# A change to a kernel

A Trainium2 kernel in raw Bass. Each change is traced through the code before it is run; then its result is given, and at the end why.

## The inputs

From the reference program:

~~~python
D_MODEL = 1024
BATCH = 1
SEQ = 512
DEPTH = 1
D_PLE = 256
RWKV_WIDTH = D_MODEL // 2
RWKV_HEAD = 64
RWKV_HEADS = RWKV_WIDTH // RWKV_HEAD
DECAY_LORA = 64
AAA_LORA = 64
GATE_LORA = 128
GN_EPS = RWKV_HEAD * 1e-5
DIFF_WIDTH = D_MODEL // 2
DIFF_HEADS = 4
DIFF_HEAD_DIM = DIFF_WIDTH // DIFF_HEADS // 2
SUBLN_EPS = 1e-5
Q_BLOCK = 128
D_FF = 4 * D_MODEL
NORM_EPS = 1e-6
RWKV_COLS = 3 * RWKV_WIDTH + DECAY_LORA + AAA_LORA + GATE_LORA
ATTN_COLS = 3 * DIFF_WIDTH
GATE_COLS = 2 * D_MODEL
IN_COLS = RWKV_COLS + ATTN_COLS + GATE_COLS
PLE_DIM = 256
EPS = 1e-6
GLA_HEADS = 4
GLA_DK = D_MODEL // 2 // GLA_HEADS
GLA_DV = D_MODEL // GLA_HEADS
GLA_RANK = 16
GLA_TAU = 16.0
GLA_CHUNK = 64
GLA_QK_W = GLA_HEADS * GLA_DK
GLA_V_W = GLA_HEADS * GLA_DV
ATT_GROUPS = ((128, 1), (512, 4), (2048, 16))
ATT_HEADS_PER_GROUP = 4
ATT_HEAD_DIM = 128
N_ATT_GROUPS = len(ATT_GROUPS)
N_ATT_HEADS = N_ATT_GROUPS * ATT_HEADS_PER_GROUP
ATT_W = ATT_HEADS_PER_GROUP * ATT_HEAD_DIM
def setup_inputs(seed=0):
    out = dict(first_inputs(seed))
    for name, value in second_inputs(seed + 1).items():
        if name != "x":
            out[name + "_2"] = value
    return out
def setup_inputs(seed=0):
    import zlib
    import numpy as np
    out = dict(_drawn_inputs(seed))
    spreads = {}
    factors = {'rwkv_w2': 8.0,
     'rwkv_a0': 3.804,
     'rwkv_a2': 4.272,
     'rwkv_k_k': 6.357,
     'rwkv_k_a': 3.326,
     'rwkv_lnx_w': 3.485,
     'rwkv_lnx_b': 8.0,
     'lam_k1': 2.745,
     'lam_k2': 4.305,
     'norm_ple_g': 7.851,
     'ln1_2': 4.016,
     'b_a_2': 3.345,
     'gla_gn_2': 22.068,
     'ln2_2': 12.078,
     'ln3_2': 200.0,
     'ln_f_2': 22.675,
     'p_2': 8.0,
     'w_pp_2': 8.0,
     'w_pg_2': 8.0,
     'rel_bias_2': 6.071}
    for name, (base, spread) in spreads.items():
        noise = np.random.default_rng([zlib.crc32(name.encode()), seed]).standard_normal(out[name].shape)
        drawn = base * np.exp(spread * noise) if base else spread * noise
        out[name] = jnp.asarray(drawn.astype(out[name].dtype))
    for name, factor in factors.items():
        out[name] = (out[name] * factor).astype(out[name].dtype)
    return out
~~~

## The kernel

This version passes the check below. Parts that the changes do not touch are left out, as marked.

~~~python
import math
from contextlib import ExitStack
import numpy as np
import concourse.bass as bass
from concourse import mybir
F32 = mybir.dt.float32
F32R = mybir.dt.float32r
ALU = mybir.AluOpType
ACT = mybir.ActivationFunctionType
AX_X = mybir.AxisListType.X
P = 128
SEQ = 512
TT = SEQ // P
D = 1024
DT = D // P
RW = 512
RT = RW // P
# ... lines 18 to 21 left out
FF_T = 4 * D // P
FF_H = FF_T // 2
NRW = 14
NRAW = 10
RING = 4
BANKS = 8
# ... lines 28 to 35 stand in the diff
PLE_BEFORE_SUM = 5
NORM_EPS = 1e-6
DECAY = math.exp(-0.5)
LAMBDA_INIT = 0.8 - 0.6 * math.exp(0.0)
DILS = (1, 4, 16)
# ... lines 41 to 43 left out
NWORK = 49
NSLAB = NWORK + 16 + 4 * RING
# ... lines 46 to 55 left out
CON = {}
# ... lines 57 to 67 left out
def block_starts():
    at, out = 0, {}
# ... lines 70 to 74 left out
BS = block_starts()
def job_order():
# ... lines 77 to 107 left out
    for m in range(0, DT, 2):
        j += [("gt", m), ("gt", m + 1)]
        j += [("og", m), ("og", m + 1), ("at", m), ("at", m + 1)]
    j += tail_jobs(2)
    return j
def both(*name):
    return [(*name, g) for g in range(2)]
def chunk_jobs():
    j = [("tr", 3, 0)] + both("LT", 0) + both("T0", 0)
    for t in range(TT):
        for n in range(1, LAST + 1):
            j += both("X", t, n) + beside(t, n)
# ... lines 120 to 126 stand in the diff
        return {1: both("M", 0) + [("tr", 0, 0)], 2: both("mv", 0) + [("tr", 1, 0)], 3: [("tr", 2, 0), ("tr", 3, 1)],
                4: [("tr", 3, 2), ("tr", 3, 3)], 5: both("LT", 1)}[n]
    s = t - 1
    return {1: both("w", s), 2: both("gh", s), 3: both("rr", s) + both("yl", s), 4: both("M", t) + [("tr", 0, t)],
            5: both("mv", t) + [("tr", 1, t), ("tr", 2, t)] + (both("LT", t + 1) if t < TT - 1 else [])}[n]
def behind(t, n):
    s = t - 1
    if n < LAST:
        c = {3: 2 * s, 4: 2 * s + 1}.get(n, 0)
        return both("st", c) if t and c else []
    j = both("yf", s) if t else []
# ... lines 138 to 144 stand in the diff
    return [("v2", g, e, t) for g in VALUE_GROUPS for e in range(2) for t in range(TT)]
def head_jobs(h):
    return [(name, g, h) for g in range(3) for name in ("q2", "k2")]
def beside_units():
# ... lines 149 to 177 left out
def attention_jobs(units, names, comps, filler):
    s, t, o = names
    j = []
    for i in range(len(units) + LAG + 1):
# ... lines 182 to 184 left out
        if LAG <= i < len(units) + LAG:
            j += [(t, *units[i - LAG])]
        if i > LAG:
            j += [(o, *units[i - LAG - 1])]
    return j
def weight_block(job):
    name, *at = job
    if name in ("rw", "hk", "hq", "hr", "gg"):
        return BS[{"rw": "rwkv", "gg": "gates2"}.get(name, name)] + at[0]
    if name == "qk":
        return BS["qk0"] + at[0] if at[0] < 2 else BS["qk1"] + at[0] - 2
# ... lines 196 to 202 stand in the diff
    if name in ("q2", "k2"):
        return BS["att_qk"] + 6 * at[1] + 2 * at[0] + ("q2", "k2").index(name)
    if name == "v2":
        return BS["att_v"] + 4 * VALUE_GROUPS.index(at[0]) + 2 * at[1]
    if name in ("wo", "f1", "f2", "pp", "pg"):
        blk = "" if at[0] == 1 else "2"
        if name in ("f1", "f2"):
            start = BS[("ff1" if name == "f1" else "ff2") + ("b" if at[1] else "") + ("_2" if blk else "")]
            return start + at[2] * (1 if name == "f1" else 2)
        return BS[{"wo": "out", "pp": "ple", "pg": "gate"}[name] + blk] + (at[1] // 4 if name == "pp" else at[1])
    return None
# ... lines 214 to 222 stand in the diff
        latest = latest if first is None else first
        begun[job] = latest
    ctx = ExitStack()
    with ctx:
# ... lines 227 to 229 left out
        def sem(name):
            if name not in named:
                named[name] = ctx.enter_context(nc.semaphore(name))
            return named[name]
# ... lines 234 to 242 left out
        h_hi = at_tile("h_hi", NWORK, [P, DT, SEQ], F32R)
        h_lo = at_tile("h_lo", NWORK + DT, [P, DT, SEQ], F32R)
        ring = at_tile("ring", NWORK + 16, [P, RING, 8, P])
        ring_lo = at_tile("ring_lo", NWORK + 16, [P, RING, 8, P], F32R)
        ring_hi = at_tile("ring_hi", NWORK + 16 + 2 * RING, [P, RING, 8, P], F32R)
# ... lines 248 to 260 left out
        bank_full = [sem(f"bank_full{b}") for b in range(BANKS)]
        bank_drained = [sem(f"bank_drained{b}") for b in range(BANKS)]
        ring_full = [sem(f"ring_full{s}") for s in range(RING)]
        ring_used = sem("ring_used")
        act_step = sem("act_step")
        dve_step = sem("dve_step")
        def bank(job):
            return psum[place[job][0]]
        def nth(*job):
            return place[job][0]
        def computed(*job):
            b, use = place[job]
            return bank_full[b], use + 1
        def is_drained(*job):
            b, use = place[job]
            return bank_drained[b], use + 1
        def blocks_to(*job):
            return min(begun[job] + RING, BS["end"])
        def V(name, i=0):
            a = VEC[name][0] + i
            return vec[:, a:a + 1]
# ... lines 282 to 287 left out
        def W(i):
            return work[:, i, :] if i < NWORK else hf[:, i - NWORK, :]
# ... lines 290 to 300 left out
        R0, K0, V0, A0, KK0, SIG0, CUM0, BO0 = 0, 4, 8, 12, 16, 20, 24, 28
# ... lines 302 to 308 left out
        Y0, G0 = 0, 39
# ... lines 310 to 334 left out
        OA_HI, OATT = 4, 24
# ... lines 336 to 359 left out
        def gate_home(job):
            return x[:, job[1], :] if job[0] == "ga" else W(GB0 + job[1])
# ... lines 362 to 367 left out
        units1 = [(hh, b) for hh in range(4) for b in range(TT)]
# ... lines 369 to 372 left out
        def _(sp):
            def load(slot, index, used=None):
                if used is not None:
                    sp.wait_ge(ring_used, used)
                sp.dma_start(ring[:, slot, :, :].rearrange("p k n -> p (k n)"),
                             stream[index, :, :]).then_inc(ring_full[slot], 16)
# ... lines 379 to 385 left out
            with sp.Fori(1, turns + 1) as turn:
                for s in range(RING):
                    sp.wait_ge(ring_used, turn * RING + (s - RING + 1))
# ... lines 389 to 452 left out
        def _(pe):
            state = {"next": 0, "release": 0, "used": 0}
            def take(*job):
                assert order[state["next"]] == job, (order[state["next"]], job)
                state["next"] += 1
                b, use = place[job]
                if use:
                    pe.wait_ge(bank_drained[b], use)
                return psum[b]
            def finish(ins, *job):
                return ins.then_inc(bank_full[place[job][0]], 1)
            def have(index):
                pe.wait_ge(sem("split_lo"), index + 1)
            def mm(out, lhsT, rhs, start, stop, last=False):
                ins = pe.matmul(out, lhsT, rhs, start=start, stop=stop, skip_group_check=True)
                if state["release"] and not last:
                    state["release"] -= 1
                    ins.then_inc(ring_used, 1)
                return ins
            def done_with(n):
                state["release"] += n
            def project(job, rhs, k0=0, kn=8):
                index = weight_block(job)
# ... lines 476 to 482 left out
                for k in range(kn):
                    ins = mm(out[:, :], ring_hi[:, s, k0 + k, :], rhs(k, 1), False, k == kn - 1, k == kn - 1)
                ins.then_inc(bank_full[nth(*job)], 1)
# ... lines 486 to 494 left out
            def project_tokens(name, e, t, hi=lambda k: h_hi[:, k, :], lo=lambda k: h_lo[:, k, :]):
                at = weight_block((*name, e, t))
# ... lines 497 to 500 left out
                for k in range(8):
                    for n, (xp, wp) in enumerate(((hi, ring_hi), (hi, ring_lo), (lo, ring_hi))):
                        last = k == 7 and n == 2
                        ins = mm(out[:, 0:2 * P].rearrange("p (b n) -> p b n", b=2), xp(k)[:, t * P:(t + 1) * P],
                                 wp[:, s0:s0 + 2, k, :], k == 0 and n == 0, last, last)
                ins.then_inc(bank_full[nth(*name, e, t)], 1)
                if t == TT - 1:
                    done_with(2)
            def squares(n):
# ... lines 510 to 514 left out
                pe.matmul(out[:, :], ONES, nr[:, 0 if n == 4 else 1, :], start=True, stop=True,
                          skip_group_check=True).then_inc(bank_full[nth("ss", n)], 1)
            def project_together(jobs, hi, lo, hi_ready, lo_ready):
# ... lines 518 to 526 left out
                for n, (job, out) in enumerate(zip(jobs, outs)):
                    for k in range(8):
                        if n == 0:
                            pe.wait_ge(sem(lo_ready), k + 1)
                        ins = mm(out[:, :], ring_hi[:, weight_block(job) % RING, k, :], lo(k), False, k == 7, k == 7)
                    ins.then_inc(bank_full[nth(*job)], 1)
# ... lines 533 to 535 left out
            def single(job, pairs, cols=SEQ, parts=P):
                for i, (out, lhsT, rhs, start, stop) in enumerate(pairs):
                    ins = mm(out, lhsT, rhs, start, stop, i == len(pairs) - 1)
                ins.then_inc(bank_full[nth(*job)], 1)
# ... lines 540 to 588 left out
            def turn1(i, hh, b):
                pe.wait_ge(sem("attn1"), i + 1)
                out = take("t", hh, b)
                for kt in range(b + 1):
                    ins = pe.transpose(out[:, kt * P:(kt + 1) * P],
                                       W(probs_tile(i, 0))[:, kt * P:(kt + 1) * P], ident)
                ins.then_inc(bank_full[nth("t", hh, b)], 1)
            def values1(i, hh, b):
                pe.wait_ge(*is_drained("t", hh, b))
                out = take("o", hh, b)
# ... lines 599 to 604 stand in the diff
                    scores1(*units1[i])
                if i in GATE_STEPS:
                    project(GATES[GATE_STEPS.index(i)], hk)
                    done_with(1)
# ... lines 609 to 614 stand in the diff
                out = take("tr", q, t)
                for m in range(RT):
                    ins = pe.transpose(out[:, m * P:(m + 1) * P],
                                       work[:, FEAT[q] + m, t * P:(t + 1) * P], ident)
                ins.then_inc(bank_full[nth("tr", q, t)], 1)
            def gate_third(job, part):
                out = bank(job) if part else take(*job)
                s = weight_block(job) % RING
                if part == 0:
                    have(weight_block(job))
                if part < 2:
                    for k in range(4 * part, 4 * part + 4):
                        mm(out[:, :], ring_hi[:, s, k, :], h_hi[:, k, :], k == 0, False)
                        mm(out[:, :], ring_lo[:, s, k, :], h_hi[:, k, :], False, False)
                else:
                    for k in range(8):
                        ins = mm(out[:, :], ring_hi[:, s, k, :], h_lo[:, k, :], False, k == 7, k == 7)
                    ins.then_inc(bank_full[nth(*job)], 1)
# ... lines 633 to 639 left out
            def side_by_side(jobs, steps):
                end = {which: n for n, (which, *_) in enumerate(steps)}
                for n, (which, out, lhsT, rhs, start, stop) in enumerate(steps):
                    ins = mm(out, lhsT, rhs, start, stop, n == end[which])
                    if n == end[which]:
                        ins.then_inc(bank_full[nth(*jobs[which])], 1)
            CORNERS = ((0, 0), (1, 1), (0, 1), (1, 0))
            DIAGONAL = ((0, 0), (1, 1)), ((1, 0), (0, 1))
            def products(name, t, lq, rq):
                jobs = both(name, t)
                outs = [take(*job) for job in jobs]
                side_by_side(jobs, [(g, outs[g][rows(c), m * CH:(m + 1) * CH], cell(lq, g, m, 2 * t + c),
                                     cell(rq, g, m, 2 * t + c), True, True) for m in range(4) for g, c in CORNERS])
            def times(jobs, left, right):
                outs = [take(*job) for job in jobs]
                side_by_side(jobs, [(g, outs[g][rows(c), m * CH:(m + 1) * CH], left(g, m)[rows(c), :],
# ... lines 656 to 668 stand in the diff
                    pe.wait_ge(sem("TT0"), t + 1)
                else:
                    for g in range(2):
                        pe.wait_ge(*is_drained("TT", t, n - 1, g))
                turned = TTB[t % 2]
                if n < LAST:
                    times(both("T", t, n), lambda g, m: turned[:, g, m, :], lambda g, m: XB[:, g, m, :])
                times(both("TT", t, n), lambda g, m: XB[:, g, m, :], lambda g, m: turned[:, g, m, :])
            def masked_values(t):
# ... lines 678 to 680 left out
                times(both("mv", t), lambda g, m: MB[:, g, m, :], lambda g, m: head(tok(3, t), m, g))
            def solved(t):
                pe.wait_ge(*is_drained("tr", 0, t))
                for g in range(2):
                    pe.wait_ge(*is_drained("mv", t, g))
                    pe.wait_ge(*is_drained("TT", t, LAST, g))
# ... lines 687 to 713 left out
            def readers(t):
                for g in range(2):
                    pe.wait_ge(*is_drained("Qb", t, g))
# ... lines 717 to 730 left out
            def next_state(c):
                pe.wait_ge(*is_drained("gh", c // 2, c % 2))
                if c > 1:
                    pe.wait_ge(sem("state"), 2 * (c - 1))
# ... lines 735 to 739 left out
            def from_states(t):
                for c in range(2):
                    pe.wait_ge(*is_drained("rr", t, c))
                    pe.wait_ge(*is_drained("gh", t, c))
                if t:
                    pe.wait_ge(sem("state"), 4 * t)
# ... lines 746 to 754 left out
            for t in range(TT):
# ... lines 756 to 795 left out
                    products("LT", t + 1, A0, KK0)
                wider(t, 5)
                if t:
                    from_states(s)
                if t < TT - 1:
# ... lines 801 to 806 stand in the diff
            gate_third(MIDGATE, 1)
            readers(TT - 1)
            gate_third(MIDGATE, 2)
            next_state(2 * TT - 2)
            pe.wait_ge(sem("sgd"), 1)
            for m in range(RT):
                out = take("lg", m)
                single(("lg", m), [(out[:, :], g2_sb[:, m * P:(m + 1) * P], SGD, True, True)])
# ... lines 815 to 827 left out
            for m in range(RT):
                pe.wait_ge(sem("sq_y"), m + 1)
# ... lines 830 to 834 left out
            for m in range(DT):
                oa = (lambda k: R(OA_HI + k), lambda k: R(Y0 + k))
# ... lines 837 to 843 left out
            def tail(blk):
# ... lines 845 to 855 left out
                for half in range(2):
# ... lines 857 to 862 left out
                    for m in range(DT):
                        job = ("f2", blk, half, m)
                        index = weight_block(job)
                        out = take(*job)
                        for b in range(2):
                            have(index + b)
                            s = (index + b) % RING
                            for k in range(8):
# ... lines 871 to 875 left out
                                last = kk == FF_H - 1
                                ins = mm(out[:, :], ring_hi[:, s, k, :], R(FF_H + kk), False, last, last)
                            done_with(1)
                        ins.then_inc(bank_full[nth(*job)], 1)
# ... lines 880 to 921 left out
            for t in range(TT):
                out = take("kt", t)
                for m in range(4):
                    ins = pe.transpose(out[:, m * P:(m + 1) * P], work[:, HK0 + m, t * P:(t + 1) * P], ident)
                ins.then_inc(bank_full[nth("kt", t)], 1)
# ... lines 927 to 979 left out
            def scores2(h, t):
# ... lines 981 to 985 left out
                for g in (1, 2):
                    at = near + far * (g - 1)
# ... lines 988 to 990 left out
            def turn2(i, h, t):
# ... lines 992 to 997 left out
                for g in (1, 2):
                    at = near + far * (g - 1)
                    ins = pe.transpose(out[0:far, (1 + g) * P:(2 + g) * P], probs[:, at:at + far], ident)
# ... lines 1001 to 1047 left out
        def _(act):
            count = {"step": 0, "split": 0}
# ... lines 1050 to 1053 left out
            def tick():
                count["step"] += 1
                return 1
            def f(out, in_, func, **kw):
                return nc.scalar.activation(out, in_, func, **kw)
# ... lines 1059 to 1101 left out
            f(vx[:, ELAM:ELAM + 2], bank(("lam",))[:, 0:2], ACT.Exp).then_inc(bank_drained[place[("lam",)][0]], 1)
            act.wait_ge(sem("shift_zero"), 2)
            for i in range(NRW):
# ... lines 1105 to 1110 left out
                f(shift_slot(i)[:, 1:513], W(homes[i]) if i < NRAW else bank(("rw", i))[:, :], ACT.Copy,
                  scale=V("rwkv_mu", i)).then_inc(sem("mu_part"), 1)
# ... lines 1113 to 1124 left out
            for m in range(RT):
                split_hi(blocks_to("lw", m))
                act.wait_ge(*computed("lw", m))
                f(W(SIG0 + m), bank(("lw", m))[:, :], ACT.Sigmoid, bias=V("rwkv_w0", m)).then_inc(bank_drained[nth("lw", m)], 1)
            for m in range(RT):
                split_hi(blocks_to("la", m))
                act.wait_ge(*computed("la", m))
                f(W(A0 + m), bank(("la", m))[:, :], ACT.Sigmoid, bias=V("rwkv_a0", m)).then_inc(bank_drained[nth("la", m)], 1)
            split_hi(blocks_to("rw", 13))
            act.wait_ge(*is_drained("rw", 13))
            f(SGD, W(GD), ACT.Sigmoid).then_inc(sem("sgd"), 1)
            for m in range(RT):
                f(W(BO0 + m), W(K0 + m), ACT.Square, scale=V("rwkv_k_k", m)).then_inc(sem("sqk"), 1)
# ... lines 1138 to 1143 left out
            for m in range(RT):
                split_hi(blocks_to("kn", m))
                act.wait_ge(*is_drained("kn", m))
                f(W(BO0 + m), W(BO0 + m), ACT.Ln).then_inc(act_step, tick())
            act.wait_ge(act_step, count["step"])
            for m in range(RT):
                f(W(BO0 + m), W(BO0 + m), ACT.Exp, scale=-0.5).then_inc(sem("inverse_k"), 1)
            for m in range(RT):
                split_hi(blocks_to("kn", m))
                act.wait_ge(sem("before"), m + 1)
# ... lines 1154 to 1221 left out
            def open_gate(i):
                job = GATES[i]
                act.wait_ge(*is_drained(*job))
                f(gate_home(job), gate_home(job), ACT.Sigmoid).then_inc(sem("gates"), 1)
# ... lines 1226 to 1228 left out
            def gate(job):
                split_hi(blocks_to(*job))
                act.wait_ge(*computed(*job))
                f(gate_home(job), bank(job)[:, :], ACT.Sigmoid).then_inc(bank_drained[nth(*job)], 1)
            copy_tile(3, 0)
            for t in range(TT):
# ... lines 1235 to 1259 left out
                        copy_half(MVB[:, g, :, :], "mv", t, g)
                    copy_tile(1, t)
                    copy_tile(2, t)
                copy_wider(t, 5)
# ... lines 1264 to 1269 stand in the diff
            copy_solved(TT - 1)
            copy_local(TT - 1)
            gate(MIDGATE)
            for m in range(RT):
                split_hi(blocks_to("lg", m))
                act.wait_ge(*computed("lg", m))
                f(W(G0 + m), bank(("lg", m))[:, :], ACT.Copy).then_inc(bank_drained[nth("lg", m)], 1)
            inverse_roots(lambda n: W(TMP + n), [("sl", n) for n in range(4)], P, 1, "root_sub")
            for m in range(RT):
                split_hi(blocks_to("mu", m))
                act.wait_ge(*is_drained("mu", m))
                act.wait_ge(sem("ob"), m + 1)
                f(W(TMP + m), W(Y0 + m), ACT.Square).then_inc(sem("sq_y"), 1)
# ... lines 1283 to 1296 stand in the diff
                act.wait_ge(sem("merged1"), m + 1)
                high_part(R(MERGED_HI + m), W(MERGED + m), "merged_hi1")
            def copy_rel(g):
                split_hi(blocks_to("rel", g))
                act.wait_ge(*computed("rel", g))
                f(work[0:12, 40 + g, 0:RELW], bank(("rel", g))[0:12, 0:RELW], ACT.Copy).then_inc(bank_drained[nth("rel", g)], 1)
            def tail(blk):
# ... lines 1304 to 1345 left out
                for m in range(DT):
                    split_hi(blocks_to("pg", blk, m if m >= TOGETHER else 0))
                    act.wait_ge(*is_drained("pg", blk, m))
                    f(W(8 + m % 4), W(8 + m % 4), ACT.Sigmoid).then_inc(sem(f"ple_gate{blk}"), 1)
# ... lines 1350 to 1375 left out
            for m in range(RT):
# ... lines 1377 to 1379 left out
                act.wait_ge(act_step, count["step"])
            for m in range(RT):
                f(W(CUMB + m), W(CUMB + m), ACT.Exp, scale=-1.0).then_inc(act_step, tick())
                act.wait_ge(act_step, count["step"])
# ... lines 1384 to 1428 left out
            def gla_gates(first, end):
                for i in range(first, end):
# ... lines 1431 to 1434 left out
                    f(W(TMP + i % 4), W(SILU + i), ACT.Sigmoid).then_inc(sem("sig_r"), 1)
# ... lines 1436 to 1495 left out
        def _(dve):
            count = {"step": 0, "split": 0}
            v = nc.vector
            def tick():
                count["step"] += 1
                return 1
            def split_lo(upto):
                for n in range(count["split"], upto):
                    dve.wait_ge(sem("split_hi"), n + 1)
                    v.tensor_tensor(ring_lo[:, n % RING, :, :], ring[:, n % RING, :, :], ring_hi[:, n % RING, :, :],
                                    ALU.subtract).then_inc(sem("split_lo"), 1)
                count["split"] = max(count["split"], upto)
# ... lines 1508 to 1579 left out
            def mix(i):
                dve.wait_ge(sem("mu_part"), i + 1)
                src = W(homes[i]) if i < NRAW else bank(("rw", i))[:, :]
                ins = v.scalar_tensor_tensor(out=W(homes[i]), in0=src, scalar=vx[:, OMU + i:OMU + i + 1],
# ... lines 1584 to 1614 left out
                v.tensor_tensor(W(SIG0 + m), W(CUM0 + m), W(SIG0 + m), ALU.subtract).then_inc(sem("before"), 1)
# ... lines 1616 to 1623 left out
            for m in range(RT):
                split_lo(weight_block(("qk", 2 + m)) + 2)
                dve.wait_ge(sem("inverse_k"), m + 1)
                v.tensor_tensor(W(KK0 + m), W(KK0 + m), W(BO0 + m), ALU.mult).then_inc(dve_step, tick())
                dve.wait_ge(dve_step, count["step"])
                split_lo(blocks_to("la", m))
                dve.wait_ge(*is_drained("la", m))
                v.tensor_scalar(W(BO0 + m), W(A0 + m), V("rwkv_k_a", m), vx[:, OKA + m:OKA + m + 1],
                                           ALU.mult, ALU.add).then_inc(dve_step, tick())
                dve.wait_ge(dve_step, count["step"])
                v.tensor_tensor(W(K0 + m), W(K0 + m), W(BO0 + m), ALU.mult).then_inc(dve_step, tick())
                dve.wait_ge(dve_step, count["step"])
# ... lines 1636 to 1642 left out
            dve.wait_ge(dve_step, count["step"])
            for m in range(RT):
                split_lo(blocks_to("bo", m))
                dve.wait_ge(*computed("bo", m))
                v.tensor_tensor(W(BO0 + m), bank(("bo", m))[:, :], W(V0 + m), ALU.mult).then_inc(bank_drained[nth("bo", m)], 1)
# ... lines 1648 to 1654 left out
            def mask1(i, hh, b):
                n = (b + 1) * P
                for c in range(2):
# ... lines 1658 to 1661 left out
                    if i >= 3 and c == 0:
                        split_lo(blocks_to("t", *units1[i - 3]))
                        dve.wait_ge(*computed("t", *units1[i - 3]))
                    ins = v.tensor_tensor_reduce(t, bank(("s", hh, b, c))[:, 0:n], bias[:, hh, SEQ - n:SEQ], 1.0, -3e38,
                                                 ALU.add, ALU.max, s[:, 0:1])
                    ins.then_inc(bank_drained[nth("s", hh, b, c)], 1)
# ... lines 1668 to 1670 left out
            def mix1(i, hh, b):
# ... lines 1672 to 1677 left out
                dve.wait_ge(dve_step, count["step"])
                v.tensor_scalar(t0, t0, s0[:, 3:4], None, ALU.mult).then_inc(dve_step, tick())
                v.tensor_scalar(s1[:, 4:5], s1[:, 3:4], vx[:, NLAM:NLAM + 1], None, ALU.mult).then_inc(dve_step, tick())
                dve.wait_ge(dve_step, count["step"])
                v.scalar_tensor_tensor(out=t0, in0=t1, scalar=s1[:, 4:5], in1=t0, op0=ALU.mult, op1=ALU.add).then_inc(sem("attn1"), 1)
# ... lines 1683 to 1697 left out
            def lower(t):
                for g in range(2):
                    masked(LTB[:, g, :, :], mask64("before"), "LT", t, g)
                for g in range(2):
                    dve.wait_ge(*is_drained("LT", t, g))
                    v.tensor_tensor(LTB[:, g, :, :], LTB[:, g, :, :], mask64("ident64"), ALU.add).then_inc(dve_step, tick())
                dve.wait_ge(dve_step, count["step"])
# ... lines 1705 to 1715 left out
            def chunk_updates(t):
                for c in range(2):
                    ch = 2 * t + c
                    split_lo(blocks_to("gh", t, c))
                    dve.wait_ge(*computed("gh", t, c))
                    o = grp(bank(("gh", t, c))[:, :])
                    v.tensor_tensor(work[:, KK0:KK0 + 4, ch * CH:(ch + 1) * CH], o[:, :, 0:HN],
                                             C("ident64").unsqueeze(1).broadcast_to([P, 4, HN]), ALU.add).then_inc(dve_step, tick())
                    v.tensor_tensor(work[:, A0:A0 + 4, ch * CH:(ch + 1) * CH], o[:, :, HN:P],
                                          pc[:, :, ch:ch + 1].broadcast_to([P, 4, HN]), ALU.mult).then_inc(bank_drained[nth("gh", t, c)], 1)
            def readers(t):
                for c in range(2):
                    ch = 2 * t + c
                    split_lo(blocks_to("rr", t, c))
                    dve.wait_ge(*computed("rr", t, c))
                    r = work[:, R0:R0 + 4, ch * CH:(ch + 1) * CH]
                    v.tensor_tensor(r, quarter(bank(("rr", t, c))), r, ALU.add).then_inc(bank_drained[nth("rr", t, c)], 1)
            def next_state(c):
                for g in range(2):
# ... lines 1735 to 1737 left out
                    ins = v.tensor_tensor(cells(K0, g, c),
                                          bank(("st", c, g))[r, 0:4 * HN].rearrange("p (m n) -> p m n", m=4),
                                          pc[r, :, c:c + 1].broadcast_to([64, 4, HN]), ALU.mult)
                    ins.then_inc(bank_drained[nth("st", c, g)], 1)
                for g in range(2):
                    dve.wait_ge(*is_drained("st", c, g))
                    v.tensor_tensor(cells(K0, g, c), cells(K0, g, c), cells(A0, g, c), ALU.add).then_inc(sem("state"), 1)
            def outputs(t):
                for g in range(2):
                    r = slice(64 * g, 64 * g + 64)
                    for c in range(2):
                        split_lo(blocks_to("yl", t, c))
                        dve.wait_ge(*is_drained("yl", t, c))
# ... lines 1751 to 1753 left out
                    if t == 0:
                        v.tensor_copy(work[r, Y0:Y0 + 4, 0:CH], grp(W(YL))[r, :, 0:CH]).then_inc(dve_step, tick())
                    v.tensor_tensor(work[r, Y0:Y0 + 4, t * P + lo:(t + 1) * P],
                                    grp(bank(("yf", t, g))[:, :])[r, :, lo:P], grp(W(YL))[r, :, lo:P],
                                    ALU.add).then_inc(bank_drained[nth("yf", t, g)], 1)
# ... lines 1759 to 1792 left out
                dve.wait_ge(sem("root_sub"), hh + 1)
                v.scalar_tensor_tensor(out=W(OB[hh]), in0=W(OB[hh]), scalar=vx[:, G08:G08 + 1], in1=W(TMP + hh),
                                            op0=ALU.mult, op1=ALU.mult).then_inc(sem("ob"), 1)
            for m in range(RT):
                split_lo(blocks_to("mu", m))
# ... lines 1798 to 1813 stand in the diff
                dve.wait_ge(sem("oa_hi"), m + 1)
                low_part(R(Y0 + m), W(Y0 + m), R(OA_HI + m), "oa_lo")
            for hh in range(4):
                dve.wait_ge(sem("ob_hi"), hh + 1)
                low_part(R(OB[hh]), W(OB[hh]), R(BO0 + hh), "ob_lo")
            def merge(blk, m, a, gate_a, b, gate_b, temp):
# ... lines 1820 to 1829 left out
                v.tensor_tensor(W(MERGED + m), temp[m % 2], temp[2 + m % 2], ALU.add).then_inc(sem(f"merged{blk}"), 1)
# ... lines 1831 to 1834 left out
            dve.wait_ge(sem("gates"), len(GATE_STEPS))
# ... lines 1836 to 1845 left out
            def tail(blk):
                n0 = 1 if blk == 1 else 5
                for m in range(DT):
# ... lines 1849 to 1851 left out
                    v.tensor_tensor(xt(m), bank(("wo", blk, m))[:, :], xt(m), ALU.add).then_inc(bank_drained[nth("wo", blk, m)], 1)
# ... lines 1853 to 1858 left out
                for half in range(2):
# ... lines 1860 to 1876 left out
                    for m in range(DT):
# ... lines 1878 to 1881 left out
                        v.tensor_tensor(xt(m), xt(m), W(32 + m % 2), ALU.add).then_inc(sem(f"x2_{blk}"), 1)
# ... lines 1883 to 1888 left out
                for m in range(DT + 1):
# ... lines 1890 to 1893 left out
                    if m:
# ... lines 1895 to 1897 left out
                        dve.wait_ge(dve_step, count["step"])
                        v.tensor_tensor(xt(m - 1), xt(m - 1), W(m - 1), ALU.add).then_inc(sem(f"x3_{blk}"), 1)
# ... lines 1900 to 1927 left out
            for m in range(RT):
                split_lo(blocks_to("z", m))
                dve.wait_ge(*computed("z", m))
                v.tensor_scalar(W(Z0 + m), bank(("z", m))[:, :], V("b_a_2", m), None, ALU.add).then_inc(bank_drained[nth("z", m)], 1)
# ... lines 1932 to 1936 left out
            for m in range(RT):
# ... lines 1938 to 1940 left out
                dve.wait_ge(dve_step, count["step"])
                v.tensor_tensor_scan(W(CUMB + m), keep[:, :], W(Z0 + m), 0.0, ALU.mult, ALU.add).then_inc(sem("cum2"), 1)
# ... lines 1943 to 1951 left out
            for m in range(RT):
# ... lines 1953 to 1962 left out
                dve.wait_ge(dve_step, count["step"])
# ... lines 1964 to 1972 left out
            dve.wait_ge(dve_step, count["step"])
            def gla_update(c):
                for hh in range(2):
# ... lines 1976 to 1982 left out
                    for e in range(2):
# ... lines 1984 to 1986 left out
                        ins = v.scalar_tensor_tensor(out=new, in0=old, scalar=dc[:, m, c:c + 1],
                                                     in1=bank(("up", c, hh))[:, 256 * e:256 * e + 256],
                                                     op0=ALU.mult, op1=ALU.add)
                        ins.then_inc(bank_drained[nth("up", c, hh)], 1) if e else ins.then_inc(dve_step, tick())
# ... lines 1991 to 2019 left out
            def gla_normed(m):
                dve.wait_ge(sem("root_g"), m + 1)
                for i in (2 * m, 2 * m + 1):
                    v.scalar_tensor_tensor(out=W(OG + i), in0=W(OG + i), scalar=V("gla_gn_2", i),
                                                      in1=W(ROOT_G + m), op0=ALU.mult, op1=ALU.mult).then_inc(dve_step, tick())
                    dve.wait_ge(dve_step, count["step"])
# ... lines 2026 to 2034 left out
            def mask2(i, h, t):
# ... lines 2036 to 2043 left out
                at = 2 * P * (h % 2)
                v.tensor_tensor_reduce(p[:, 0:near], b[:, 0:near], bias[:, h // 2, at + 2 * P - near:at + 2 * P], 1.0, -3e38,
                                       ALU.add, ALU.max, s[:, 0:1]).then_inc(dve_step, tick())
                v.tensor_tensor_reduce(pair(p), pair(b), bias[:, 2:4, h * P + P - far:h * P + P], 1.0, -3e38,
                                       ALU.add, ALU.max, s[:, 1:2]).then_inc(bank_drained[nth("s2", h, t)], 1)
                dve.wait_ge(dve_step, count["step"])
                dve.wait_ge(*is_drained("s2", h, t))
                v.tensor_scalar(s[:, 2:3], s[:, 0:1], s[:, 1:2], -1.0, ALU.max, ALU.mult).then_inc(sem("negmax2"), 1)
            def scale2(i, h, t):
# ... lines 2053 to 2056 left out
                dve.wait_ge(dve_step, count["step"])
# ... lines 2058 to 2091 left out
def shape_constants():
# ... lines 2093 to 2095 left out
    def put(name, a, k=0):
        at = CON[name][0] + k * P
# ... lines 2098 to 2115 left out
    for g, dil in enumerate(DILS):
# ... lines 2117 to 2125 left out
        relc[32, g, :] = np.where(band, 0.0, NEG)
    return con, dist, relc
def column_blocks(w, n=P):
    k, cols = w.shape
    return w.reshape(k // P, P, cols // n, n).transpose(2, 1, 0, 3).reshape(cols // n, P, k // P * n)
def long_blocks(w):
    k, cols = w.shape
    return (w.reshape(k // D, 8, P, cols // P, P).transpose(3, 0, 2, 1, 4).reshape(cols // P * (k // D), P, D))
def weight_stream(a):
    w = a["w_in"][0]
    rw = column_blocks(w[:, 0:1792])
    q, k, v = (column_blocks(w[:, 1792 + 512 * i:1792 + 512 * (i + 1)]) for i in range(3))
# ... lines 2138 to 2144 stand in the diff
        out = []
        for h in range(2):
            out += [up[FF_H * h:FF_H * (h + 1)], down[:, 2 * h:2 * h + 2].reshape(2 * DT, P, D)]
        return out
    def four(w):
        return column_blocks(w).reshape(2, 4, P, 2 * P).transpose(0, 2, 1, 3).reshape(2, P, D)
    parts = [rw, qk[0:2], v, qk[2:8], gates1, pab, column_blocks(a["w_out"][0])]
# ... lines 2152 to 2154 left out
    at = 3088
    att = column_blocks(w[:, at:at + 4608])
# ... lines 2157 to 2159 left out
    gate = column_blocks(w[:, at + 4608:at + 4608 + 2048])
# ... lines 2161 to 2171 left out
    for name, (at, n) in VEC.items():
# ... lines 2173 to 2208 left out
~~~

## The check

Each version is built for the chip and then run in the instruction-level simulator with its race detector on. The run must end, and the outputs must be finite and agree with the reference within bounds. A version can fail by a data race, a semaphore race, a deadlock, NaN or inf, wrong values, a read of memory that it has not written, or a refusal by the build. The simulator fills memory that was never written with NaN and refuses most reads of bytes that still belong to an earlier tile.

## Change 1, to the kernel above

~~~diff
--- before.py
+++ after.py
@@ -28,8 +28,10 @@
 TOGETHER = 3
 LEVELS = (1, 2, 4, 8, 16, 32)
 GATES = [(name, m) for m in range(DT) for name in ("ga", "gb")]
+GATES[11:15] = [("ga", 6), ("gb", 5), ("gb", 6), ("ga", 7)]
 GATE_STEPS = (0, 1, 2, 4, 5, 7, 9, 11, 13, 15, 16)
-MIDGATE = GATES[len(GATE_STEPS)]
+SLICED = GATES[len(GATE_STEPS)]
+MIDGATE = GATES[len(GATE_STEPS) + 1]
 LAST = len(LEVELS) - 1
 LAG = 2
 VALUE_GROUPS = (1, 2, 0)
@@ -120,7 +122,7 @@
             j += both("T", t, n) if n < LAST else []
             j += both("TT", t, n) + behind(t, n)
     t = TT - 1
-    j += both("w", t) + [MIDGATE] + both("gh", t) + both("rr", t) + both("yl", t)
+    j += [SLICED] + both("w", t) + [MIDGATE] + both("gh", t) + both("rr", t) + both("yl", t)
     return j + both("st", 2 * t) + [("lg", m) for m in range(RT)] + both("yf", t)
 def beside(t, n):
     if t == 0:
@@ -138,7 +140,7 @@
     j += both("T0", t + 1) if t < TT - 1 else []
     return j + both("Qb", t) + both("Qk", t)
 def late_gates():
-    return GATES[len(GATE_STEPS) + 1:]
+    return GATES[len(GATE_STEPS) + 2:]
 def chunks_of(t):
     return range(2 * t, 2 * t + (2 if t < TT - 1 else 1))
 def value_jobs():
@@ -196,7 +198,7 @@
     if name in ("av", "hv"):
         return BS["v"] + 2 * at[0] if name == "av" else BS["hv"] + 4 * at[0] + 2 * at[1]
     if name in ("ga", "gb", "pa", "pb"):
-        return (BS["gates"] + 2 * at[0] + "ab".index(name[1])) if name[0] == "g" else BS["pab"] + at[0]
+        return BS["gates"] + GATES.index(job) if name[0] == "g" else BS["pab"] + at[0]
     if name in ("at", "gt", "og"):
         start = BS["merge2"] + 5 * (at[0] // 2)
         return start + {"gt": at[0] % 2, "og": 2 + at[0] % 2, "at": 4}[name]
@@ -214,9 +216,22 @@
 def two_blocks(nc, stream, xT, pT, p2T, vecs, cons, dist, w2a2, g2, wha, wa2, relc, reltab, scratch, spill, outT):
     order = job_order()
     place = {}
-    for n, job in enumerate(order):
-        assert job not in place
-        place[job] = (n % BANKS, n // BANKS)
+    used, turn, held = [0] * BANKS, 0, None
+    for job in order:
+        assert job not in place or job == SLICED
+        if job == SLICED:
+            continue
+        if job == ("o", 3, 2):
+            held = turn % BANKS
+            place[SLICED] = (held, used[held])
+            used[held] += 1
+        elif job == ("T0", 2, 0):
+            held = None
+        if turn % BANKS == held:
+            turn += 1
+        place[job] = (turn % BANKS, used[turn % BANKS])
+        used[turn % BANKS] += 1
+        turn += 1
     begun, latest = {}, 0
     for job in order:
         first = weight_block(job)
@@ -599,6 +614,24 @@
                 single(("o", hh, b), [(out[:, 0:P], work[:, V1 + kt, hh * P:(hh + 1) * P],
                                        nr[:, i % 2, kt * P:(kt + 1) * P], kt == 0, kt == b)
                                       for kt in range(b + 1)])
+            passes = {"done": 0}
+            def slices(n):
+                out, s = bank(SLICED), weight_block(SLICED) % RING
+                if passes["done"] == 0:
+                    b, use = place[SLICED]
+                    pe.wait_ge(bank_drained[b], use)
+                    have(weight_block(SLICED))
+                for p in range(passes["done"], passes["done"] + n):
+                    k = p // 2 if p < 16 else p - 16
+                    last = p == 23
+                    if p >= 16:
+                        ins = mm(out[:, :], ring_hi[:, s, k, :], h_lo[:, k, :], False, last, last)
+                    else:
+                        mm(out[:, :], (ring_lo if p % 2 else ring_hi)[:, s, k, :], h_hi[:, k, :], p == 0, False)
+                passes["done"] += n
+                if passes["done"] == 24:
+                    ins.then_inc(bank_full[nth(*SLICED)], 1)
+                    done_with(1)
             pe.wait_ge(*is_drained("av", 1, TT - 1))
             for i in range(len(units1) + LAG + 1):
                 if i < len(units1):
@@ -609,6 +642,8 @@
                 if LAG <= i < len(units1) + LAG:
                     turn1(i - LAG, *units1[i - LAG])
                 if i > LAG:
+                    if i >= len(units1) + LAG - 1:
+                        slices(2 if i == len(units1) + LAG - 1 else 4)
                     values1(i - LAG - 1, *units1[i - LAG - 1])
             pe.wait_ge(sem("hats"), 4)
             def turn_tile(q, t):
@@ -656,13 +691,19 @@
                                      right(g, m)[rows(c), :], True, True)
                                     for phase in DIAGONAL for m in range(4) for c, g in phase])
             def first_inverse(t):
+                if t < 2:
+                    slices(9 - 6 * t)
                 pe.wait_ge(sem("lower"), t + 1)
                 times(both("T0", t), lambda g, m: LTB[:, g, m, :], lambda g, m: C("ident64"))
             def off_diagonal(t, n):
+                if (t, n) == (0, 1):
+                    slices(5)
                 for g in range(2):
                     pe.wait_ge(*(is_drained("T", t, n - 1, g) if n > 1 else is_drained("T0", t, g)))
                 times(both("X", t, n), lambda g, m: LTB[:, g, m, :], lambda g, m: TB[:, g, m, :])
             def wider(t, n):
+                if (t, n) == (0, LAST):
+                    slices(1)
                 for g in range(2):
                     pe.wait_ge(*is_drained("X", t, n, g))
                 if n == 1:
@@ -801,6 +842,8 @@
                     first_inverse(t + 1)
                 products("Qb", t, A0, R0)
                 products("Qk", t, K0, R0)
+            assert order[state["next"]] == SLICED and passes["done"] == 24
+            state["next"] += 1
             solved(TT - 1)
             gate_third(MIDGATE, 0)
             chunk_updates(TT - 1)
@@ -1264,6 +1307,9 @@
                 if t < TT - 1:
                     for i in range(4 * t, min(4 * t + 4, len(GATE_STEPS))):
                         open_gate(i)
+                    if t == 0:
+                        act.wait_ge(*computed(*SLICED))
+                        f(gate_home(SLICED), bank(SLICED)[:, :], ACT.Sigmoid).then_inc(bank_drained[nth(*SLICED)], 1)
                 else:
                     for hh in range(4):
                         square_sub(hh)
@@ -1283,14 +1329,14 @@
             for job in late_gates()[0:1]:
                 gate(job)
             inverse_roots(lambda n: W(8 + n), [("va", n) for n in range(4)], HN, 2, "root_y")
-            for job in late_gates()[1:]:
-                gate(job)
             for m in range(RT):
                 split_hi(blocks_to("va", m))
                 act.wait_ge(sem("oa"), m + 1)
                 high_part(R(OA_HI + m), W(Y0 + m), "oa_hi")
             for hh in range(4):
                 high_part(R(BO0 + hh), W(OB[hh]), "ob_hi")
+            for job in late_gates()[1:]:
+                gate(job)
             for m in range(DT):
                 split_hi(blocks_to("pb", m))
                 act.wait_ge(*is_drained("pb", m))
@@ -1798,16 +1844,22 @@
                 dve.wait_ge(*computed("mu", m))
                 v.scalar_tensor_tensor(out=W(Y0 + m), in0=bank(("mu", m))[:, :], scalar=-1.0 / HN, in1=W(Y0 + m),
                                              op0=ALU.mult, op1=ALU.add).then_inc(bank_drained[nth("mu", m)], 1)
+            for m in range(RT):
+                split_lo(blocks_to("lg", m))
+                dve.wait_ge(*is_drained("lg", m))
+                v.scalar_tensor_tensor(out=W(BO0 + m), in0=W(BO0 + m), scalar=V("rwkv_lnx_b", m), in1=W(G0 + m),
+                                       op0=ALU.add, op1=ALU.mult).then_inc(sem("biased"), 1)
+                dve.wait_ge(sem("sq_y"), m + 1)
+                v.scalar_tensor_tensor(out=W(Y0 + m), in0=W(Y0 + m), scalar=V("rwkv_lnx_w", m), in1=W(G0 + m),
+                                       op0=ALU.mult, op1=ALU.mult).then_inc(sem("gated"), 1)
             split_lo(blocks_to("va", RT - 1))
             for m in range(RT):
                 dve.wait_ge(sem("root_y"), m + 1)
-                v.scalar_tensor_tensor(out=W(Y0 + m), in0=W(Y0 + m), scalar=V("rwkv_lnx_w", m), in1=W(8 + m),
-                                                  op0=ALU.mult, op1=ALU.mult).then_inc(dve_step, tick())
+                dve.wait_ge(sem("gated"), m + 1)
+                v.tensor_tensor(W(Y0 + m), W(Y0 + m), W(8 + m), ALU.mult).then_inc(dve_step, tick())
                 dve.wait_ge(dve_step, count["step"])
-                v.scalar_tensor_tensor(out=W(Y0 + m), in0=W(Y0 + m), scalar=V("rwkv_lnx_b", m), in1=W(BO0 + m),
-                                                  op0=ALU.add, op1=ALU.add).then_inc(dve_step, tick())
-                dve.wait_ge(dve_step, count["step"])
-                v.tensor_tensor(W(Y0 + m), W(Y0 + m), W(G0 + m), ALU.mult).then_inc(sem("oa"), 1)
+                dve.wait_ge(sem("biased"), m + 1)
+                v.tensor_tensor(W(Y0 + m), W(Y0 + m), W(BO0 + m), ALU.add).then_inc(sem("oa"), 1)
                 if m == 2:
                     split_lo(weight_block(("pa", 0)) + 1)
             for m in range(RT):
@@ -2138,7 +2190,7 @@
     gate = column_blocks(w[:, 3328:5376])
     qk = np.stack([q, k], 1).reshape(8, P, D)
     pab = np.concatenate([column_blocks(a["w_proj_a"][0]), column_blocks(a["w_proj_b"][0])], 2)
-    gates1 = np.stack([gate[0:8], gate[8:16]], 1).reshape(16, P, D)
+    gates1 = np.stack([gate[m + (8 if name == "gb" else 0)] for name, m in GATES], 0)
     def halves(up, down):
         up = column_blocks(up)
         down = long_blocks(down).reshape(DT, 4, P, D)
~~~

### Trace

1. Hunks in order.
- Constants: `GATES[11:15]` reordered; SLICED = GATES[11] = ("ga", 6), MIDGATE = GATES[12] = ("gb", 5).
- `chunk_jobs`: SLICED listed before w(3). `late_gates` starts at 13.
- `weight_block`: gates by `GATES.index(job)`.
- `place`: uneven bank map, one bank held from ("o",3,2) to ("T0",2,0).
- PE: `slices(n)` and its calls; assert and `next` step before `solved(TT-1)`.
- ACT: sigmoid of SLICED at t == 0; late gates [1:] moved behind oa_hi and ob_hi.
- DVE: y tail rewritten on Y0, BO0, G0 and W(8+m), with new semaphores `biased` and `gated`.
- Host: gates1 stacked in GATES order.

2. Gate list. Old indices 11 to 14 are gb5, ga6, gb6, ga7; the new ones are ga6, gb5, gb6, ga7. All 16 remain once each. The host takes gate[m] for ga and gate[m+8] for gb in the same order that `GATES.index` returns, so block 11 holds ga6. MIDGATE is gb5 as before, and indices 0 to 10 stay put. Values agree.

3. Number of passes. len(units1) = 16 and LAG = 2, so i runs 0 to 18. At i = 17 `slices(2)`, at i = 18 `slices(4)`: 6. `first_inverse(0)` gives 9: 15. `off_diagonal(0,1)` gives 5: 20. `wider(0,5)` gives 1: 21. `first_inverse(1)` gives 9 - 6 = 3: 24. Passes 0 to 15 alternate ring_hi and ring_lo against h_hi[k], k = p//2; 16 to 23 use ring_hi against h_lo[p-16]. That is the same three-term product as `gate_third`. `ins` is set in the last call (p = 21, 22, 23), and p = 23 carries last=True, so it gets only the bank_full increment.

4. Is the partial sum safe between slices? Only p = 0 has start. The Trainium skill's PSUM page says a first_mm clears bits in its own bank only. At i = 17 `values1(14)` is unit (3,2), so the held bank opens exactly before ("o",3,2). From there `if turn % BANKS == held: turn += 1` skips it until ("T0",2,0), and `first_inverse(1)` finishes earlier than that. No foreign start enters the bank.

5. Use counts. `place[SLICED] = (held, used[held])` then used += 1. The first slice waits bank_drained[b] >= use, which is the previous owner. The next owner after T0(2,0) waits for use + 1, supplied by the ACT sigmoid. Each job still increments once. The later list entry hits `continue`, and the assert admits it. The PE assert sits outside the t loop, after Qk(3), where order holds SLICED; then w, MIDGATE, gh follow as `solved` and `gate_third` take them.

6. Is block 11 split in time? `blocks_to` is begun + 4. From gate 8 (step 13) the bound is gates+12, which already includes 11; after gate 10 it is gates+14. Block 13 needs the release of block 9 only. After SLICED's done_with(1), block 15 may load. Jobs before SLICED's list place keep bound gates+14; w(3) asks gates+15, and MIDGATE asks gates+16, needing block 11 released. That release rides on a following non-last mm in T0(1). No ring cycle.

7. Can ACT waiting for SLICED lock PE? ACT waits after `copy_wider(0, 5)` and open_gate 0 to 3. PE needs drains up to TT(0,5), which ACT has already issued, and LT(1), which DVE drains. The three last slices come before the "lower" wait and before T0(1) is taken. PE reaches them, so ACT proceeds.

8. Seven banks instead of eight for two token tiles: at t = 1, n = 5 the run is X X mv mv tr tr LT LT TT TT yf yf T0 T0 Qb Qb Qk Qk. A job waits for the one seven back; mv precedes tr and wider in ACT's printed order. Parts of both drain orders are left out, so a rare cycle cannot be excluded, though none shows.

9. Home of SLICED: `x[:, 6, :]`, now written in the chunk phase at t = 0. x[:, 0] to x[:, 5] are already gate homes by then. Whether tile 6 carries scratch sits in lines left out. The same holds for W(GB0+6), because the first late gate is now gb6, written before the root_y pass instead of after. No conflict is visible.

10. DVE tail algebra. Old: (Y·w·root + b + BO)·G. New: (Y·w·G)·root + (BO + b)·G. Equal up to rounding. Does Y0 get overwritten before its square is taken? `dve.wait_ge(sem("sq_y"), m + 1)` precedes the overwrite, and the square waits for mu drained and ob, both issued earlier by DVE. G0 is covered by is_drained lg. The VectorE page warns that same-engine read-after-write needs a semaphore: `gated`, dve_step and `biased` waits stand before each dependent read. V(...) scalars are [P,1] and the operands are SBUF tiles with 128 partitions, legal.

11. BO0 is later overwritten by `high_part(R(BO0 + hh), ...)`. ACT first waits oa up to 4, and oa is now the increment on the very add that reads BO0. The removed dve_step wait between the two old steps has its counterpart before that add.

12. Moved late gates. ga7 and gb7 drain after oa_hi and ob_hi. oa needs va, drained in inverse_roots, and root_y; none needs ga7's bank unless PE gets eight jobs on. The splits for them are covered: MIDGATE's bound gates+16 includes blocks 13 to 15. DVE's new loop asks `blocks_to("lg", m)`, also gates+16, is_drained lg, and sq_y, which needs no later DVE work. Closed on the printed lines.

13. Does the merge see SLICED's sigmoid? Its waits are left out. If they name only MIDGATE and late gates, the order still follows through the held bank: PE waits its drain before the next owner, and later gates depend on PE.

14. Nothing found fails. The riskiest new accesses are the accumulation across foreign matmuls, closed by the skip of the held bank, and the earlier writes of x[:, 6, :] and W(GB0+6), whose old contents cannot be seen. The version is expected to pass, with residual risk of an overlap at those homes.

Verdict before the run: it passes the check (chance of passing: 75 in 100).

### Result

The version passed the check.

## Why change 1 passed

A near version deadlocked:

~~~text
DeadlockException: Deadlock detected!
simulate(): machine quiescent with 29 timeline(s) still parked — deadlock:
  core 0 I-12872: parked on SemWait { wait: SyncWait { sync_type: semaphore, id: 107, ant_name: Some("bank_full7"), wait_mode: sem_ge_imm, wait_value: Some(23), wait_reg: None }, receive_overhead_ns: 8 }
  core 0 I-143: parked on SemWait { wait: SyncWait { sync_type: semaphore, id: 132, ant_name: Some("merged1"), wait_mode: sem_ge_imm, wait_value: Some(1), wait_reg: None }, receive_overhead_ns: 8 }
[cut]
~~~

From that version to this one:

~~~diff
--- before.py
+++ after.py
@@ -226,5 +226,5 @@
             place[SLICED] = (held, used[held])
             used[held] += 1
-        elif job == ("Qb", 0, 0):
+        elif job == ("T0", 2, 0):
             held = None
         if turn % BANKS == held:
@@ -1308,5 +1308,5 @@
                     for i in range(4 * t, min(4 * t + 4, len(GATE_STEPS))):
                         open_gate(i)
-                    if t == 1:
+                    if t == 0:
                         act.wait_ge(*computed(*SLICED))
                         f(gate_home(SLICED), bank(SLICED)[:, :], ACT.Sigmoid).then_inc(bank_drained[nth(*SLICED)], 1)
~~~

The easiest place to break is the held bank's next owner. The PE's `take` waits on `bank_drained` of SLICED, and only ACT's sigmoid gives that increment. ACT issues it at `if t == 0:`, after `copy_wider(0, 5)`. Its wait for all 24 passes can be met, because `slices(9 - 6 * t)` in `first_inverse(1)` comes before the wait on `lower`. The map keeps the bank out of rotation until `("T0", 2, 0)`, near the end of tile 1, so the drain never depends on a job behind that owner.

The near version freed the bank at `("Qb", 0, 0)` but drained it at `if t == 1:`. The next eight jobs are two Qb, two Qk, X, X, w, w, and one of them must get the bank. Its `take` waits for a sigmoid that ACT reaches only after the copies of tile 1. Those copies need later PE jobs such as `mv` of tile 1, which `copy_half` reads. This is a cycle on every schedule.

The message fits: I-12872 waits for `bank_full7` >= 23, likely a consumer of a matmul that the blocked PE never issued, and `merged1` >= 1 is likely far downstream. The PE's own wait is in the cut part. The rule, that a bank's next owner must not precede work the drain waits for, comes from the code. Each of the two edits alone was not run.

On a chip. No chip run of this version is shown, and a pass in the simulator leaves that open.

The trace in hindsight. The forecast was right. Step 7 decided it, with steps 4 and 5: the passes end in `first_inverse(1)`, ACT's wait at t = 0 can be met, and the next owner waits for that drain. The trace did not set the place of the next owner against the place of the sigmoid in ACT's loop, which is what the near version broke; step 14 named the accumulation and the homes as the riskiest instead. Step 8 left the seven-bank order open, and step 9 left the homes `x[:, 6, :]` and `W(GB0+6)` open; the pass settles both for the simulator. Steps 8, 9 and 13 rested on left-out lines. Step 12's remark on eight jobs was not counted.

To carry over. When a PSUM bank is held out of a rotation for an accumulation spread over other work, find the first job that gets the bank back, and check that the draining instruction stands in its engine's order before anything that needs that job or a later one.
